# A change to a kernel

A Trainium2 kernel in raw Bass for eight cores. Each change is traced through the code before it is run; then its result is given, and at the end why.

## The inputs

From the reference program:

~~~python
D_MODEL = 2048
BATCH = 2
SEQ = 4096
DEPTH = 1
HEAD_DIM = 128
N_HEADS_DIL = 8
D_DIL = N_HEADS_DIL * HEAD_DIM
DIL_PATTERNS = ((128, 1), (512, 4), (2048, 16))
BLOCK = 128
N_GROUPS_SG = 4
SG_CHUNK = 128
SG_GROUP_DIM = 128
D_SG = N_GROUPS_SG * SG_GROUP_DIM
N_HEADS_MEM = 4
D_MEM_ATTN = N_HEADS_MEM * HEAD_DIM
N_MEM = 256
D_MIX = D_DIL + D_SG + D_MEM_ATTN
D_IN_PROJ = 3 * D_DIL + 2 * D_SG + D_MEM_ATTN
N_BUCKETS = 32
MAX_DISTANCE = 2048
D_FF = -(-(8 * D_MODEL) // (3 * 256)) * 256
DEEPNORM_ALPHA = (2 * DEPTH) ** 0.25
DEEPNORM_BETA = (8 * DEPTH) ** -0.25
LN_EPS = 1e-5
kernel_name = "hybrid_dilated_sgmlp_memxattn_deepnorm_block"
def setup_inputs(seed: int = 0) -> dict:
    key = jax.random.key(seed)
    ks = jax.random.split(key, 20)
    n = jax.random.normal
    f32 = jnp.float32
    return {
        "x": n(ks[0], (BATCH, SEQ, D_MODEL), f32),
        "mem": n(ks[1], (BATCH, N_MEM, D_MODEL), f32),
        "w_in": n(ks[2], (DEPTH, D_MODEL, D_IN_PROJ), f32) * D_MODEL ** -0.5,
        "rel_bias": n(ks[3], (N_BUCKETS, N_HEADS_DIL), f32) * 0.5,
        "sg_ln_g": 1.0 + 0.02 * n(ks[4], (DEPTH, D_SG), f32),
        "sg_ln_b": 0.02 * n(ks[5], (DEPTH, D_SG), f32),
        "w_spatial": n(ks[6], (DEPTH, N_GROUPS_SG, SG_CHUNK, SG_CHUNK), f32) * SG_CHUNK ** -0.5,
        "b_spatial": 1.0 + 0.02 * n(ks[7], (DEPTH, N_GROUPS_SG, SG_CHUNK), f32),
        "w_mem_kv": n(ks[8], (DEPTH, D_MODEL, 2 * D_MEM_ATTN), f32) * D_MODEL ** -0.5,
        "w_out": n(ks[9], (DEPTH, D_MIX, D_MODEL), f32) * (D_MIX ** -0.5 * DEEPNORM_BETA),
        "ln1_g": 1.0 + 0.02 * n(ks[10], (DEPTH, D_MODEL), f32),
        "ln1_b": 0.02 * n(ks[11], (DEPTH, D_MODEL), f32),
        "w_gate": n(ks[12], (DEPTH, D_MODEL, D_FF), f32) * D_MODEL ** -0.5,
        "w_up": n(ks[13], (DEPTH, D_MODEL, D_FF), f32) * D_MODEL ** -0.5,
        "w_down": n(ks[14], (DEPTH, D_FF, D_MODEL), f32) * (D_FF ** -0.5 * DEEPNORM_BETA),
        "ln2_g": 1.0 + 0.02 * n(ks[15], (DEPTH, D_MODEL), f32),
        "ln2_b": 0.02 * n(ks[16], (DEPTH, D_MODEL), f32),
    }
~~~

## The kernel

This version passes the check below. Parts that the changes do not touch are left out, as marked.

~~~python
import contextlib
import math
import numpy as np
import concourse.bass as bass
import concourse.mybir as mybir
from concourse.bass_utils import run_bass_kernel_spmd
F32 = mybir.dt.float32
BF16 = mybir.dt.bfloat16
AF = mybir.ActivationFunctionType
ALU = mybir.AluOpType
K = 1024
NF = 44
ALPHA = float(2.0 ** 0.25)
SCALE = float(128.0 ** -0.5)
# ... lines 15 to 21 left out
KA = list(range(8, 16)) + list(range(7))
KB = KA + [7]
# ... lines 24 to 27 left out
OWN_T = list(range(16, 24))
HALO_T = list(range(15, -1, -1))
V_ORDER = [(p, t) for p in range(4) for t in OWN_T] + [(p, t) for p in range(4) for t in HALO_T]
V_SEQ = {pt: n for n, pt in enumerate(V_ORDER)}
def head_units(h):
    units = [("r1", i) for i in range(4)] + [("r4", i) for i in range(4)] + [("r16", i) for i in range(4)]
# ... lines 34 to 51 stand in the diff
    for h in range(8):
        for u in head_units(h):
            key = (h,) + u
            if u[0] != "mem":
                st_of[key] = st_n % 2
                st_prev[key] = st_last.get(st_n % 2)
                st_last[st_n % 2] = key
                st_n += 1
            slots = []
            for _ in range(2 if u[0] == "mem" else 1):
                slots.append(pt_n % 4)
                pt_n += 1
            pt_of[key] = slots
            pt_prev[key] = [pt_last.get(s) for s in slots]
            for s in slots:
                pt_last[s] = key
# ... lines 68 to 70 left out
def build_program():
    nc = bass.Bass("TRN2", target_bir_lowering=False)
    def din(name, shape):
        return nc.dram_tensor(name, shape, F32, kind="ExternalInput")
# ... lines 75 to 113 left out
    ocatT = A("ocatT", [128, 16, 1024], BF16, 96 * K)
    ring = [A(f"ring{i}", [128, 16, 256], BF16, (128 + 8 * i) * K) for i in range(4)]
    def headset(b, off):
        return dict(QT=A(f"QT{b}", [128, 1024], BF16, off), Q16=A(f"QS{b}", [128, 16, 64], BF16, off + 2 * K),
                    KN=A(f"KN{b}", [128, 1536], BF16, off + 4 * K), KH=A(f"KH{b}", [128, 16, 128], BF16, off + 7 * K),
                    KO=A(f"KO{b}", [128, 16, 64], BF16, off + 11 * K))
# ... lines 120 to 126 left out
    acc = A("acc", [128, 2, 1024], F32, 187 * K)
# ... lines 128 to 155 left out
    woc = [A(f"woc{c}", [128, 16, 512], BF16, 16 * c * K) for c in range(4)]
# ... lines 157 to 181 left out
    def Yc(c):
        return Y0[:, :, :] if c == 0 else Y1[:, c - 1, :, :] if c < 5 else Y5[:, :, :]
    def Yt(c, t):
        return Yc(c)[:, t, :] if c < 6 else Yr[t % 4][:, (c - 6) * 256:(c - 5) * 256]
    def xtile(k, t):
        if t < 16:
# ... lines 188 to 195 stand in the diff
        return halo + own if h == 7 else own + halo
    def by_dve(name):
        if name[0] == "v":
            return V_SEQ[name[1:]] % 2 == 0
        if name[0] == "km":
            return name[1] % 2 == 0
        if name[0] == "vm":
            return name[2] % 2 == 0
        return name[0] in ("ko", "kh") and name[2] in ((0,) if name[0] == "ko" else (3, 1))
    with contextlib.ExitStack() as st:
# ... lines 206 to 208 left out
        full = [sem(f"full{b}") for b in range(8)]
# ... lines 210 to 229 left out
        rdm_ready, rden, normed = sem("rdm_ready"), sem("rden"), sem("normed")
        ln1_var, ln1_std, x1_piece, xb_piece = sem("ln1_var"), sem("ln1_std"), sem("x1_piece"), sem("xb_piece")
        ln2_var, ln2_std, y_piece = sem("ln2_var"), sem("ln2_std"), sem("y_piece")
        dve_step, act_step = sem("dve_step"), sem("act_step")
        PS = {}
        def bank(name):
            return psf[PS[name][0]]
        def wait_full(e, name):
            e.wait_ge(full[PS[name][0]], PS[name][1])
        def wait_free(e, name):
            e.wait_ge(free[PS[name][0]], PS[name][1])
        p_nth, p_n = {}, [0] * 4
        for h in range(8):
            for u in head_units(h):
# ... lines 244 to 247 left out
        with nc.Block() as block:
            @block.tensor
            def _(e):
                def begin(name):
                    n = len(PS)
                    PS[name] = (n % 8, n // 8 + 1)
                    if n >= 8:
                        e.wait_ge(free[n % 8], n // 8)
                    return psf[n % 8]
                GT = [(g, tb) for g in range(4) for tb in range(2)]
                for g, tb in GT:
                    begin(("u", g, tb))
                for s in range(9):
                    e.wait_ge(p0_in[s], 32)
                    if s < 8:
                        for k in KS[s]:
                            for g, tb in GT:
                                e.matmul(bank(("u", g, tb))[:, :], lhsT=uw[:, k, g * 128:(g + 1) * 128],
                                         rhs=xTo[:, k, tb * 512:(tb + 1) * 512], start=(k == 0), stop=False)
                    else:
                        for g, tb in GT:
                            for k in KS[s]:
                                ins = e.matmul(bank(("u", g, tb))[:, :], lhsT=uw[:, k, g * 128:(g + 1) * 128],
                                               rhs=xTo[:, k, tb * 512:(tb + 1) * 512], start=False, stop=(k == 15))
                            ins.then_inc(full[PS["u", g, tb][0]], 1)
                def group(name, lhs, rhs, width=512, n=16):
                    ps = begin(name)
                    for k in range(n):
                        ins = e.matmul(ps[:, 0:width], lhsT=lhs(k), rhs=rhs(k), start=(k == 0), stop=(k == n - 1))
                    ins.then_inc(full[PS[name][0]], 1)
                for pi in range(2):
# ... lines 279 to 281 left out
                    if pi == 0:
                        e.wait_ge(consts, 3)
                        for r in range(3):
                            ps = begin(("rel", r))
                            e.matmul(ps[:, 0:384], lhsT=relrep[:, :, :].rearrange("p a h -> p (a h)"), rhs=ohs[:, r, :],
                                     start=True, stop=True).then_inc(full[PS["rel", r][0]], 1)
                def v_group(p, t):
                    group(("v", p, t), lambda k: xtile(k, t), lambda k: ring[p][:, k, :], 256)
                def mix_group(i):
                    g, half = i // 2, i % 2
                    pv = begin(("mix", i))[:, :].rearrange("p (c i) -> p c i", i=128)
                    e.wait_ge(vln_ready, 4 * half + 4)
                    for ch in range(4):
                        ins = e.matmul(pv[:, ch, :], lhsT=vln[:, 4 * half + ch, g * 128:(g + 1) * 128], rhs=wsTm[:, g, :],
                                       start=True, stop=True)
                    ins.then_inc(full[PS["mix", i][0]], 1)
                for p in range(4):
# ... lines 299 to 301 left out
                    for j, t in enumerate(OWN_T):
# ... lines 303 to 331 left out
                def qk_feed(h):
                    e.wait_ge(ring_in[h % 2], 16 * (h // 2 + (2 if h % 2 == 0 else 3)))
                    sl = ring[h % 2]
                    for name in qk_names(h):
                        c0 = 0 if name[0] == "q" else 128
                        ps = begin(name)
                        for k in range(16):
                            rhs = xTh[:, name[2], k, :] if name[0] == "kh" else xTo[:, k, name[2] * 512:(name[2] + 1) * 512]
                            ins = e.matmul(ps[:, :], lhsT=sl[:, k, c0:c0 + 128], rhs=rhs, start=(k == 0), stop=(k == 15))
                            if k == 15:
                                ins.then_inc(full[PS[name][0]], 1)
                            yield
                def wo0_feed():
# ... lines 345 to 360 stand in the diff
                    if kind == "mem":
                        hm, tb = i // 2, i % 2
                        wait_free(e, ("qm", hm, tb))
                        if i == 0:
                            wait_free(e, ("km", 3))
                            wait_free(e, ("km", 2))
                        for m in range(2):
                            e.matmul(begin(("ms", i, m))[:, :], lhsT=KmT[:, hm, m * 128:(m + 1) * 128],
                                     rhs=ocatT[:, 12 + hm, tb * 512:(tb + 1) * 512],
# ... lines 370 to 378 stand in the diff
                        for j in range(4):
                            c = 4 * i + j
                            e.matmul(sh[:, j, :], lhsT=KH[:, c, :], rhs=Q16[:, c, :], start=True, stop=True)
                        for a in range(2):
                            c = 4 * i + 2 * a
                            ins = e.matmul(so[:, a, :], lhsT=KO[:, c:c + 2, :].rearrange("p c i -> p (c i)"),
                                           rhs=Q16[:, c:c + 2, :].rearrange("p c i -> p (c i)"), start=True, stop=True)
                    else:
                        sv = ps[:, :].rearrange("p (b t q) -> p b t q", b=2, t=2, q=128)
                        for blk in range(2):
                            n = 2 * i + blk if kind == "r1" else blk
                            if kind == "r1":
                                kcur, kprev = KN[:, 512 + 128 * n:640 + 128 * n], KN[:, 384 + 128 * n:512 + 128 * n]
                                qs = QT[:, 128 * n:128 * n + 128]
                            else:
                                kcur, kprev = cols(KN, i + 512 * (n + 1), 4, 128), cols(KN, i + 512 * n, 4, 128)
                                qs = cols(QT, i + 512 * n, 4, 128)
                            e.matmul(sv[:, blk, 0, :], lhsT=kcur, rhs=qs, start=True, stop=True)
                            ins = e.matmul(sv[:, blk, 1, :], lhsT=kprev, rhs=qs, start=True, stop=True)
                    ins.then_inc(full[PS["S", h, kind, i][0]], 1)
                def weighted(h, kind, i):
                    if kind == "mem":
                        hm = i // 2
                        pa, pb = pt_of[h, "mem", i]
                        bd, bn = begin(("md", i)), begin(("mn", i))
# ... lines 404 to 409 left out
                        e.matmul(bd[:, :], lhsT=vones[:, VOWN, :], rhs=pTt[pb][:, :], start=False,
                                 stop=True).then_inc(full[PS["md", i][0]], 1)
                        e.matmul(bn[:, :], lhsT=Vm[:, 0, hm * 128:(hm + 1) * 128], rhs=pTt[pa][:, :], start=True, stop=False)
                        e.matmul(bn[:, :], lhsT=Vm[:, 1, hm * 128:(hm + 1) * 128], rhs=pTt[pb][:, :], start=False,
                                 stop=True).then_inc(full[PS["mn", i][0]], 1)
# ... lines 415 to 417 left out
                    ps = begin(("pv", h, kind, i))
                    ov = ps[:, :].rearrange("p (a q) -> p a q", a=2)
                    if i == 0:
                        if kind == "r1":
# ... lines 422 to 427 left out
                    if kind == "r16":
# ... lines 429 to 436 left out
                        ins = e.matmul(ov[:, 1, :], lhsT=vones[:, V16A, :], rhs=pt[:, 0:256], start=False, stop=True)
                    else:
                        for blk in range(2):
                            if kind == "r1":
# ... lines 441 to 446 left out
                            num, den = ov[:, 0, blk * 128:(blk + 1) * 128], ov[:, 1, blk * 128:(blk + 1) * 128]
                            e.matmul(num, lhsT=Vt[:, vcur, :], rhs=pc, start=True, stop=False)
                            e.matmul(num, lhsT=Vt[:, vprev, :], rhs=pp, start=False, stop=True)
                            e.matmul(den, lhsT=vones[:, VOWN, :], rhs=pc, start=True, stop=False)
                            ins = e.matmul(den, lhsT=vones[:, valid, :], rhs=pp, start=False, stop=True)
# ... lines 452 to 472 stand in the diff
                                   start=(j == 0), stop=(j == 15))
                    if j == 15:
                        ins.then_inc(full[PS["wo", t, c][0]], 1)
                def transposes(t):
                    e.wait_ge(xb_piece, 3 * t + 3)
                    for half in range(2):
                        pb = begin(("tr", t, half))[:, :].bitcast(BF16)
                        for kk in range(8):
                            k = half * 8 + kk
                            ins = e.transpose(out=pb[:, kk * 128:(kk + 1) * 128], in_=xb[t % 2][:, k * 128:(k + 1) * 128],
                                              identity=identb[:, :])
                        ins.then_inc(full[PS["tr", t, half][0]], 1)
                def wo_c0(t):
                    ps = begin(("wo0b", t))
                    e.matmul(ps[:, :], lhsT=ocatT[:, 7, t * 128:(t + 1) * 128], rhs=woc[0][:, 7, :],
                             start=True, stop=True).then_inc(full[PS["wo0b", t][0]], 1)
                for t in range(8):
                    if t == 0:
                        held = {}
                        for c in range(1, 4):
                            e.wait_ge(wo_in[c], 32)
                            held[c] = begin(("wo", 0, c))
                            for j in range(15):
                                wo_mm(c, 0, held[c], j)
                        e.wait_ge(normed, 8)
                        wo_c0(0)
                        wo_mm(1, 0, held[1], 15)
                    else:
                        wo_c0(t)
                        ps = begin(("wo", t, 1))
                        for j in range(16):
                            wo_mm(1, t, ps, j)
                    if t >= 2:
                        transposes(t - 2)
                    for c in (2, 3):
                        if t == 0:
                            wo_mm(c, 0, held[c], 15)
                        else:
                            ps = begin(("wo", t, c))
                            for j in range(16):
                                wo_mm(c, t, ps, j)
                transposes(6)
                for n, (f, tb) in enumerate(GU_ORDER):
# ... lines 516 to 532 left out
            def _(e):
                steps = 0
                for g in range(4):
                    for tb in range(2):
                        name = ("u", g, tb)
                        wait_full(e, name)
                        e.activation(out=uT[:, g, tb * 512:(tb + 1) * 512], in_=bank(name)[:, :],
                                     func=AF.Gelu_apprx_tanh).then_inc(free[PS[name][0]], 1)
                for pi in range(2):
                    for t in range(8):
                        name = ("vg", pi, t)
                        wait_full(e, name)
                        e.activation(out=vg[:, t, pi * 256:(pi + 1) * 256], in_=bank(name)[:, 0:256],
                                     func=AF.Gelu_apprx_tanh).then_inc(free[PS[name][0]], 1)
                def v_evac(p, t):
# ... lines 548 to 554 left out
                    e.copy(out=vst[n % NVST][:, :], in_=bank(name)[:, 0:256]).then_inc(free[PS[name][0]], 1)
                for p in range(4):
                    for j, t in enumerate(OWN_T):
# ... lines 558 to 571 left out
                for h in (1, 3):
                    name = ("km", h)
                    wait_full(e, name)
                    e.copy(out=KmT[:, h, :], in_=bank(name)[:, 0:256]).then_inc(free[PS[name][0]], 1)
# ... lines 576 to 580 left out
                for pi in range(2):
                    name = ("vm", pi, 1)
                    wait_full(e, name)
                    e.copy(out=Vm[:, 1, pi * 256:(pi + 1) * 256], in_=bank(name)[:, 0:256]).then_inc(free[PS[name][0]], 1)
# ... lines 585 to 590 left out
                def qk_evac(name):
                    kind, h, tb = name
                    if kind != "q" and by_dve(name):
                        return
                    H = hs[h % 2]
                    ps = bank(name)
                    wait_full(e, name)
                    by_16 = ps[:, :].rearrange("p (i c) -> p c i", c=16)
                    if kind == "q":
                        e.mul(out=H["QT"][:, tb * 512:(tb + 1) * 512], in_=ps[:, :], mul=SCALE)
                        ins = e.mul(out=H["Q16"][:, :, 32 * tb:32 * tb + 32], in_=by_16, mul=SCALE)
                    elif kind == "ko":
                        e.copy(out=H["KN"][:, 512 + tb * 512:1024 + tb * 512], in_=ps[:, :])
                        ins = e.copy(out=H["KO"][:, :, 32 * tb:32 * tb + 32], in_=by_16)
                    else:
                        ins = e.copy(out=H["KH"][:, :, 32 * tb:32 * tb + 32], in_=by_16)
                    ins.then_inc(free[PS[name][0]], 1)
                def free_probabilities(key):
                    for was in pt_prev[key]:
                        if was is not None:
                            wait_full(e, ("mn", was[2]) if was[1] == "mem" else ("pv",) + was)
                def exps(h, kind, i):
                    key = (h, kind, i)
                    free_probabilities(key)
                    if kind == "mem":
                        for m in range(2):
                            name = ("ms", i, m)
                            wait_full(e, name)
                            e.activation(out=pTt[pt_of[key][m]][:, :], in_=bank(name)[:, :],
                                         func=AF.Exp).then_inc(free[PS[name][0]], 1)
                        return
                    s = pt_of[key][0]
                    if key == (0, "r1", 0):
                        for b in range(NVST):
                            e.wait_ge(vst_out[b], 16 * 8)
                    wait_free(e, ("S",) + key)
                    e.activation(out=pTt[s][:, :], in_=stt[st_of[key]][:, :], func=AF.Exp).then_inc(p_ready[s], 1)
                def weighted_evac(h, kind, i):
                    if kind == "mem":
                        wait_full(e, ("md", i))
                        if i >= 1:
                            wait_free(e, ("mn", i - 1))
                        e.activation(out=rdm[:, :], in_=bank(("md", i))[:, :], func=AF.Ln).then_inc(free[PS["md", i][0]], 1)
                        wait_free(e, ("md", i))
                        e.activation(out=rdm[:, :], in_=rdm[:, :], func=AF.Exp, scale=-1.0).then_inc(rdm_ready, 1)
                    elif kind == "r1" and i % 2 == 1:
                        name = ("pv", h, kind, i)
                        wait_full(e, name)
                        if h >= 1:
# ... lines 640 to 665 stand in the diff
                    for i, (cs, src) in enumerate(((slice(0, 512), xc0[:, t, :]), (slice(512, 1280), xr[t % 3][:, 0:768]),
                                                   (slice(1280, 2048), xr[t % 3][:, 768:1536]))):
                        e.wait_ge(x1_piece, 3 * t + i + 1)
                        e.copy(out=xb[t % 2][:, cs], in_=src).then_inc(xb_piece, 1)
                def transposed(t):
                    for half in range(2):
                        name = ("tr", t, half)
                        wait_full(e, name)
                        e.copy(out=x1T[:, half * 8:half * 8 + 8, t * 128:(t + 1) * 128],
                               in_=bank(name)[:, :].bitcast(BF16).rearrange("p (k d) -> p k d", d=128)).then_inc(free[PS[name][0]], 1)
# ... lines 676 to 685 left out
                for n, (f, tb) in enumerate(GU_ORDER):
# ... lines 687 to 690 left out
                    e.activation(out=sgt[tb][:, :], in_=bank(name)[:, :], func=AF.Silu).then_inc(free[PS[name][0]], 1)
# ... lines 692 to 697 left out
            def _(e):
                steps = 0
                e.memset(relx[32:33, :], -30000.0).then_inc(dve_step, 1)
                steps += 1
# ... lines 702 to 704 left out
                e.wait_ge(dve_step, steps)
# ... lines 706 to 709 left out
                for r in range(3):
                    name = ("rel", r)
                    wait_full(e, name)
                    e.tensor_copy(out=gsb[:, r, :], in_=bank(name)[:, 0:384]).then_inc(free[PS[name][0]], 1)
                def v_evac(p, t):
# ... lines 715 to 721 left out
                    e.tensor_copy(out=vst[n % NVST][:, :], in_=bank(name)[:, 0:256]).then_inc(free[PS[name][0]], 1)
                for p in range(4):
                    for j, t in enumerate(OWN_T):
                        v_evac(p, t)
                        if p < 2 and j % 2 == 1:
# ... lines 727 to 731 left out
                            steps += 1
                            e.wait_ge(dve_step, steps)
                            e.bn_aggr(out=mv[:, 0:2], in_=stats_b[:, c, :]).then_inc(dve_step, 1)
                            steps += 1
                            e.wait_ge(dve_step, steps)
# ... lines 737 to 740 left out
                            e.wait_ge(dve_step, steps)
# ... lines 742 to 744 left out
                            e.wait_ge(dve_step, steps)
# ... lines 746 to 765 left out
                for h in (0, 2):
                    name = ("km", h)
                    wait_full(e, name)
                    e.tensor_copy(out=KmT[:, h, :], in_=bank(name)[:, 0:256]).then_inc(free[PS[name][0]], 1)
                for t in HALO_T:
                    v_evac(1, t)
                for pi in range(2):
                    name = ("vm", pi, 0)
                    wait_full(e, name)
                    e.tensor_copy(out=Vm[:, 0, pi * 256:(pi + 1) * 256], in_=bank(name)[:, 0:256]).then_inc(free[PS[name][0]], 1)
# ... lines 776 to 780 left out
                def qk_evac(name):
                    kind, h, tb = name
                    if kind == "q" or not by_dve(name):
                        return
                    H = hs[h % 2]
                    ps = bank(name)
                    wait_full(e, name)
                    by_16 = ps[:, :].rearrange("p (i c) -> p c i", c=16)
                    if kind == "ko":
                        e.tensor_copy(out=H["KN"][:, 512 + tb * 512:1024 + tb * 512], in_=ps[:, :])
                        ins = e.tensor_copy(out=H["KO"][:, :, 32 * tb:32 * tb + 32], in_=by_16)
                    else:
                        if tb == 3:
                            e.tensor_copy(out=H["KN"][:, 0:512], in_=ps[:, :])
                        ins = e.tensor_copy(out=H["KH"][:, :, 32 * tb:32 * tb + 32], in_=by_16)
                    ins.then_inc(free[PS[name][0]], 1)
                def add_bias(h, kind, i):
                    if kind == "mem":
                        return
                    key = (h, kind, i)
                    name = ("S",) + key
                    if i == 0:
                        if kind == "r1":
                            e.wait_ge(t1_in, 16 * (h + 1))
                        elif kind == "r4":
                            e.wait_ge(t4_in, 16 * (h + 1))
                        else:
                            e.wait_ge(t16_in, 48 * (h + 1))
                    if key == (0, "r1", 0):
                        for b in range(NVST):
                            e.wait_ge(vst_out[b], 16 * 8)
                    wait_full(e, name)
                    was = st_prev[key]
                    if was is not None:
                        e.wait_ge(p_ready[pt_of[was][0]], p_nth[was])
                    s, ps = stt[st_of[key]], bank(name)
                    if kind == "r16":
                        e.tensor_tensor(out=s[:, 0:256].rearrange("p (j i) -> p j i", i=64),
                                        in0=ps[:, 0:256].rearrange("p (j i) -> p j i", i=64),
                                        in1=T16h[:, :].unsqueeze(1).broadcast_to([128, 4, 64]), op=ALU.add)
                        ins = e.tensor_tensor(out=s[:, 256:512].rearrange("p (a q) -> p a q", q=128),
                                              in0=ps[:, 256:512].rearrange("p (a q) -> p a q", q=128),
                                              in1=T16o[:, :].unsqueeze(1).broadcast_to([128, 2, 128]), op=ALU.add)
                    else:
                        T = T1 if kind == "r1" else T4
                        ins = e.tensor_tensor(out=s[:, :].rearrange("p (b j) -> p b j", b=2),
                                              in0=ps[:, :].rearrange("p (b j) -> p b j", b=2),
                                              in1=T[:, :].unsqueeze(1).broadcast_to([128, 2, 256]), op=ALU.add)
                    ins.then_inc(free[PS[name][0]], 1)
                def weighted_evac(h, kind, i):
                    if kind == "mem":
                        name = ("mn", i)
                        hm, tb = i // 2, i % 2
                        wait_full(e, name)
                        e.wait_ge(rdm_ready, i + 1)
                        e.tensor_tensor(out=ocatT[:, 12 + hm, tb * 512:(tb + 1) * 512], in0=bank(name)[:, :], in1=rdm[:, :],
                                        op=ALU.mult).then_inc(free[PS[name][0]], 1)
                        return
                    name = ("pv", h, kind, i)
                    ps = bank(name)
                    if kind == "r1":
                        if i % 2 == 1:
                            return
                        wait_full(e, name)
                        if h >= 1:
                            e.wait_ge(normed, h)
                        ins = e.tensor_copy(out=acc[:, :, 256 * i:256 * i + 256], in_=ps[:, :].rearrange("p (a q) -> p a q", a=2))
                    elif kind == "r4":
                        wait_full(e, name)
                        if i == 0:
                            wait_free(e, ("pv", h, "r1", 2))
                            wait_free(e, ("pv", h, "r1", 3))
                            wait_free(e, ("pv", h, "r1", 1))
                        to = acc[:, :, i:i + 4 * 255 + 1:4]
                        ins = e.tensor_tensor(out=to, in0=ps[:, :].rearrange("p (a q) -> p a q", a=2), in1=to, op=ALU.add)
                    else:
                        wait_full(e, name)
                        if i == 0:
                            wait_free(e, ("pv", h, "r4", 3))
                        to = acc[:, :, :].rearrange("p a (i c) -> p a c i", c=16)[:, :, 4 * i:4 * i + 4, :]
                        ins = e.tensor_tensor(out=to, in0=ps[:, :].rearrange("p (a c i) -> p a c i", a=2, i=64), in1=to, op=ALU.add)
                    ins.then_inc(free[PS[name][0]], 1)
                def head_norm(h):
                    e.wait_ge(rden, h + 1)
                    e.tensor_tensor(out=ocatT[:, h, :], in0=acc[:, 0, :], in1=acc[:, 1, :], op=ALU.mult).then_inc(normed, 1)
                def wo0_evac(t):
                    name = ("wo0", t)
                    wait_full(e, name)
                    if t == 0:
                        e.wait_ge(xc0_in, 16)
                    e.scalar_tensor_tensor(out=xc0[:, t, :], in0=xc0[:, t, :], scalar=ALPHA, in1=bank(name)[:, :],
# ... lines 872 to 896 stand in the diff
                    wait_full(e, name)
                    wait_free(e, ("wo0", t))
                    e.tensor_tensor(out=xc0[:, t, :], in0=bank(name)[:, :], in1=xc0[:, t, :],
                                    op=ALU.add).then_inc(free[PS[name][0]], 1)
                    wait_free(e, name)
                    e.bn_stats(out=stats_c[:, t, 0, :], in_=xc0[:, t, :])
                def wo_evac(t, c):
# ... lines 904 to 908 left out
                    e.scalar_tensor_tensor(out=ap, in0=ap, scalar=ALPHA, in1=bank(name)[:, :], op0=ALU.mult,
# ... lines 910 to 912 left out
                def ln1_norm(t, steps):
# ... lines 914 to 916 left out
                    steps += 1
                    e.wait_ge(dve_step, steps)
# ... lines 919 to 921 left out
                    for ap, cs in ((xc0[:, t, :], slice(0, 512)), (xr[t % 3][:, 0:768], slice(512, 1280)),
# ... lines 923 to 925 left out
                        steps += 1
                        e.wait_ge(dve_step, steps)
                        e.scalar_tensor_tensor(out=ap, in0=ap, scalar=mv[:, 2:3], in1=ln1b[:, cs], op0=ALU.mult,
                                               op1=ALU.add).then_inc(x1_piece, 1)
                    return steps
                for t in range(8):
                    wo0b_evac(t)
                    wo_evac(t, 1)
                    if t >= 1:
                        steps = ln1_norm(t - 1, steps)
                    wo_evac(t, 2)
                    wo_evac(t, 3).then_inc(dve_step, 1)
                    steps += 1
                    e.wait_ge(dve_step, steps)
                    e.bn_aggr(out=mv_c[:, t, 0:2], in_=stats_c[:, t, :, :].rearrange("p c s -> p (c s)")).then_inc(dve_step, 1)
                    steps += 1
                    e.wait_ge(dve_step, steps)
                    e.tensor_scalar_add(out=mv_c[:, t, 2:3], in0=mv_c[:, t, 1:2], scalar1=LN_EPS).then_inc(ln1_var, 1)
                steps = ln1_norm(7, steps)
                for f, tb in GU_ORDER:
# ... lines 946 to 948 left out
                    e.tensor_tensor(out=hT_ap(f, slice(tb * 512, (tb + 1) * 512)), in0=bank(name)[:, :], in1=sgt[tb][:, :],
                                    op=ALU.mult).then_inc(free[PS[name][0]], 1)
                def ln2_norm(t, steps):
# ... lines 952 to 954 left out
                    steps += 1
                    e.wait_ge(dve_step, steps)
                    if t == 0:
                        e.wait_ge(ln2_in, 32)
                    for ap, lo, n in ((Y1[:, :, t, :], 256, 4), (Y5[:, t:t + 1, :], 1280, 1), (Y0[:, t:t + 1, :], 0, 1),
# ... lines 960 to 964 left out
                        steps += 1
                        e.wait_ge(dve_step, steps)
# ... lines 967 to 969 left out
                for c, t in DN_ORDER:
# ... lines 971 to 981 left out
                    ins = e.bn_stats(out=stats_d[:, t, c, :], in_=ap)
                    if c == 7:
                        ins.then_inc(dve_step, 1)
                        steps += 1
                        e.wait_ge(dve_step, steps)
                        e.bn_aggr(out=mv_d[:, t, 0:2], in_=stats_d[:, t, :, :].rearrange("p c s -> p (c s)")).then_inc(dve_step, 1)
                        steps += 1
                        e.wait_ge(dve_step, steps)
                        e.tensor_scalar_add(out=mv_d[:, t, 2:3], in0=mv_d[:, t, 1:2], scalar1=LN_EPS).then_inc(ln2_var, 1)
                        if t >= 1:
                            steps = ln2_norm(t - 1, steps)
                steps = ln2_norm(7, steps)
            @block.gpsimd
            def _(e):
# ... lines 996 to 1038 left out
                for h in range(6):
                    wait_full(e, qk_names(h)[-1])
                    cast(ring[h % 2][:, :, :], piece(d_winqk, h + 2)).then_inc(ring_in[h % 2], 16)
                def load_wo(c):
                    v = d_wout.ap()[c].rearrange("p (k c) -> p k c", c=512)
                    for i in range(2):
                        cast(woc[c][:, 8 * i:8 * i + 8, :], v[:, 8 * i:8 * i + 8, :]).then_inc(wo_in[c], 16)
                wait_full(e, ("kh", 7, 0))
# ... lines 1047 to 1053 left out
                e.wait_ge(normed, 8)
# ... lines 1055 to 1076 left out
            def _(e):
# ... lines 1078 to 1121 left out
                for h in range(7):
                    wait_full(e, ("pv", h, "r1", 3))
                    load_V1(h + 1)
                    wait_full(e, ("pv", h, "r4", 3))
                    load_V4(h + 1)
                    wait_full(e, ("pv", h, "r16", 3))
                    load_V16(h + 1)
                wait_full(e, qk_names(7)[-1])
# ... lines 1130 to 1132 left out
                wait_full(e, ("S", 6, "r16", 3))
                load_xr(0)
                load_xr(1)
                e.wait_ge(normed, 8)
# ... lines 1137 to 1255 left out
~~~

## The check

Each version is built for the chip and then run in the instruction-level simulator with its race detector on. The run must end, and the outputs must be finite and agree with the reference within bounds. A version can fail by a data race, a semaphore race, a deadlock, NaN or inf, wrong values, a read of memory that it has not written, or a refusal by the build. The simulator fills memory that was never written with NaN and refuses most reads of bytes that still belong to an earlier tile.

## Change 1, to the kernel above

~~~diff
--- before.py
+++ after.py
@@ -34,18 +34,16 @@
     for j, i in enumerate(MEM_OF[h]):
         units.insert(6 + 4 * j, ("mem", i))
     return units
-def feed_plan(sizes, n):
-    left, pos, plan = sum(sizes), 0, []
-    ends = [sum(sizes[:g + 1]) for g in range(len(sizes))]
-    for i in range(n):
-        q = -(-left // (2 * (n - i)))
-        slots = []
-        for _ in range(2):
-            m = min(q, left)
-            slots.append((m, [g for g, e in enumerate(ends) if pos < e <= pos + m]))
-            pos, left = pos + m, left - m
-        plan.append(slots)
-    return plan
+LAG = 2
+SEQ = [(h,) + u for h in range(8) for u in head_units(h)]
+def feed_plan(groups, n):
+    left, pos, plan = len(groups), 0, []
+    end = {g: i for i, g in enumerate(groups)}
+    for i in range(2 * n):
+        m = -(-left // max(2 * n - 1 - i, 1))
+        plan.append((m, sorted((g for g, e in end.items() if pos <= e < pos + m), key=end.get)))
+        pos, left = pos + m, left - m
+    return [plan[2 * i:2 * i + 2] for i in range(n)]
 def unit_buffers():
     st_n = pt_n = 0
     st_of, pt_of, st_prev, pt_prev, st_last, pt_last = {}, {}, {}, {}, {}, {}
@@ -188,8 +186,17 @@
             return xTh[:, t // 4, k, (t % 4) * 128:(t % 4 + 1) * 128]
         return xTo[:, k, (t - 16) * 128:(t - 15) * 128]
     st_of, pt_of, st_prev, pt_prev = unit_buffers()
-    qk_plan = {h: feed_plan([16] * 8, len(head_units(h))) for h in range(7)}
-    wo_plan = feed_plan([15] * 8, 12)
+    plans = {h: feed_plan([g for g in range(8) for _ in range(16)], len(head_units(h))) for h in range(7)}
+    WO0 = ([(t, j) for t in range(3) for j in range(14)] + [(t, 14) for t in range(3)]
+           + [(t, j) for t in range(3, 8) for j in range(15)])
+    plans[7] = feed_plan([t for t, j in WO0], 12)
+    def slots_of(n):
+        h = SEQ[n][0]
+        return plans[h][n - sum(len(head_units(x)) for x in range(h))]
+    def unit_index(n):
+        return n - sum(len(head_units(x)) for x in range(SEQ[n][0]))
+    def head_ends(n):
+        return n + 1 == len(SEQ) or SEQ[n + 1][0] != SEQ[n][0]
     def qk_names(h):
         own = [("q", h, 0), ("q", h, 1), ("ko", h, 0), ("ko", h, 1)]
         halo = [("kh", h, 3), ("kh", h, 2), ("kh", h, 1), ("kh", h, 0)]
@@ -345,16 +352,16 @@
                     e.wait_ge(wo_in[0], 32)
                     e.wait_ge(mixed, 8)
                     wait_free(e, ("mn", 7))
-                    for t in range(8):
-                        ps = begin(("wo0", t))
-                        for j, k in enumerate(KA):
-                            if t == 0 and k == 6:
-                                e.wait_ge(normed, 7)
-                            ins = e.matmul(ps[:, :], lhsT=ocatT[:, k, t * 128:(t + 1) * 128], rhs=woc[0][:, k, :],
-                                           start=(j == 0), stop=(j == 14))
-                            if j == 14:
-                                ins.then_inc(full[PS["wo0", t][0]], 1)
-                            yield
+                    for t, j in WO0:
+                        ps = begin(("wo0", t)) if j == 0 else bank(("wo0", t))
+                        k = KA[j]
+                        if t == 0 and k == 6:
+                            e.wait_ge(normed, 7)
+                        ins = e.matmul(ps[:, :], lhsT=ocatT[:, k, t * 128:(t + 1) * 128], rhs=woc[0][:, k, :],
+                                       start=(j == 0), stop=(j == 14))
+                        if j == 14:
+                            ins.then_inc(full[PS["wo0", t][0]], 1)
+                        yield
                 def scores(h, kind, i):
                     H = hs[h % 2]
                     QT, KN, Q16, KH, KO = H["QT"], H["KN"], H["Q16"], H["KH"], H["KO"]
@@ -370,9 +377,15 @@
                                      start=True, stop=True).then_inc(full[PS["ms", i, m][0]], 1)
                         return
                     ps = begin(("S", h, kind, i))
-                    if i == 0:
-                        for name in qk_names(h):
+                    if kind == "r1" and i == 0:
+                        for name in (("q", h, 0), ("ko", h, 0), ("kh", h, 3)):
                             wait_free(e, name)
+                    if kind == "r1" and i == 2:
+                        wait_free(e, ("q", h, 1))
+                        wait_free(e, ("ko", h, 1))
+                    if kind == "r16" and i == 0:
+                        for tb in range(3):
+                            wait_free(e, ("kh", h, tb))
                     if kind == "r16":
                         sh = ps[:, 0:256].rearrange("p (j i) -> p j i", i=64)
                         so = ps[:, 256:512].rearrange("p (a q) -> p a q", q=128)
@@ -452,21 +465,19 @@
                     ins.then_inc(full[PS["pv", h, kind, i][0]], 1)
                 for _ in qk_feed(0):
                     pass
-                for h in range(8):
-                    units = head_units(h)
-                    feed = qk_feed(h + 1) if h < 7 else wo0_feed()
-                    plan = qk_plan[h] if h < 7 else wo_plan
-                    for i, u in enumerate(units):
-                        scores(h, *u)
-                        for _ in range(plan[i][0][0]):
-                            next(feed, None)
-                        if i >= 1:
-                            weighted(h, *units[i - 1])
-                        for _ in range(plan[i][1][0]):
-                            next(feed, None)
-                    weighted(h, *units[-1])
-                    for _ in feed:
-                        pass
+                feed = None
+                for n, u in enumerate(SEQ):
+                    if unit_index(n) == 0:
+                        feed = qk_feed(u[0] + 1) if u[0] < 7 else wo0_feed()
+                    scores(*u)
+                    for _ in range(slots_of(n)[0][0]):
+                        next(feed, None)
+                    if n >= LAG:
+                        weighted(*SEQ[n - LAG])
+                    for _ in range(slots_of(n)[1][0]):
+                        next(feed, None)
+                for u in SEQ[-LAG:]:
+                    weighted(*u)
                 def wo_mm(c, t, ps, j):
                     k = KB[j]
                     ins = e.matmul(ps[:, :], lhsT=ocatT[:, k, t * 128:(t + 1) * 128], rhs=woc[c][:, k, :],
@@ -640,26 +651,28 @@
                             e.wait_ge(normed, h)
                         e.copy(out=acc[:, :, 256 * i:256 * i + 256],
                                in_=bank(name)[:, :].rearrange("p (a q) -> p a q", a=2)).then_inc(free[PS[name][0]], 1)
+                def finish(n, steps):
+                    h = SEQ[n][0]
+                    weighted_evac(*SEQ[n])
+                    if head_ends(n):
+                        wait_free(e, ("pv", h, "r16", 3))
+                        e.activation(out=acc[:, 1, :], in_=acc[:, 1, :], func=AF.Ln).then_inc(act_step, 1)
+                        steps += 1
+                        e.wait_ge(act_step, steps)
+                        e.activation(out=acc[:, 1, :], in_=acc[:, 1, :], func=AF.Exp, scale=-1.0).then_inc(rden, 1)
+                    return steps
                 for name in qk_names(0):
                     qk_evac(name)
-                for h in range(8):
-                    units = head_units(h)
-                    for i, u in enumerate(units):
-                        exps(h, *u)
-                        if h < 7:
-                            for g in qk_plan[h][i][0][1]:
-                                qk_evac(qk_names(h + 1)[g])
-                        if i >= 1:
-                            weighted_evac(h, *units[i - 1])
-                        if h < 7:
-                            for g in qk_plan[h][i][1][1]:
-                                qk_evac(qk_names(h + 1)[g])
-                    weighted_evac(h, *units[-1])
-                    wait_free(e, ("pv", h, "r16", 3))
-                    e.activation(out=acc[:, 1, :], in_=acc[:, 1, :], func=AF.Ln).then_inc(act_step, 1)
-                    steps += 1
-                    e.wait_ge(act_step, steps)
-                    e.activation(out=acc[:, 1, :], in_=acc[:, 1, :], func=AF.Exp, scale=-1.0).then_inc(rden, 1)
+                for n, u in enumerate(SEQ):
+                    exps(*u)
+                    for s in range(2):
+                        if u[0] < 7:
+                            for g in slots_of(n)[s][1]:
+                                qk_evac(qk_names(u[0] + 1)[g])
+                        if s == 0 and n >= LAG:
+                            steps = finish(n - LAG, steps)
+                for n in range(len(SEQ) - LAG, len(SEQ)):
+                    steps = finish(n, steps)
                 def ln1_copies(t):
                     if t >= 2:
                         wait_full(e, ("tr", t - 2, 1))
@@ -872,25 +885,21 @@
                                            op0=ALU.mult, op1=ALU.add).then_inc(free[PS[name][0]], 1)
                 for name in qk_names(0):
                     qk_evac(name)
-                for h in range(8):
-                    units = head_units(h)
-                    for i, u in enumerate(units):
-                        add_bias(h, *u)
-                        if h > 0 and i == 1:
-                            head_norm(h - 1)
-                        for g in (qk_plan[h] if h < 7 else wo_plan)[i][0][1]:
+                for n, u in enumerate(SEQ):
+                    h = u[0]
+                    add_bias(*u)
+                    if h > 0 and unit_index(n) == LAG:
+                        head_norm(h - 1)
+                    for s in range(2):
+                        for g in slots_of(n)[s][1]:
                             if h < 7:
                                 qk_evac(qk_names(h + 1)[g])
                             else:
                                 wo0_evac(g)
-                        if i >= 1:
-                            weighted_evac(h, *units[i - 1])
-                        for g in (qk_plan[h] if h < 7 else wo_plan)[i][1][1]:
-                            if h < 7:
-                                qk_evac(qk_names(h + 1)[g])
-                            else:
-                                wo0_evac(g)
-                    weighted_evac(h, *units[-1])
+                        if s == 0 and n >= LAG:
+                            weighted_evac(*SEQ[n - LAG])
+                for u in SEQ[-LAG:]:
+                    weighted_evac(*u)
                 head_norm(7)
                 def wo0b_evac(t):
                     name = ("wo0b", t)
~~~

### Trace

1. The hunks, in order.
- Hunk 1: `feed_plan` takes a group list; `LAG = 2` and `SEQ`, a flat unit list, are added.
- Hunk 2: `plans`, `WO0`, `slots_of`, `unit_index` and `head_ends`; `plans[7]` spreads `WO0` over 12 units.
- Hunk 3: `wo0_feed` follows `WO0`; it opens PSUM banks ("wo0", t) and waits on `normed`.
- Hunk 4: the `scores` waits on `free` for q, ko and kh are split among r1/0, r1/2 and r16/0.
- Hunk 5: the PE main loop runs `weighted` two units late, across heads.
- Hunk 6: on ACT, `finish` and the lagged loop (acc, `act_step`, `rden`).
- Hunk 7: the DVE lagged loop; `head_norm(h-1)` moves to unit index 2.

2. `feed_plan` for heads 0 to 6. There are 128 entries, and a head has 12 units plus its mem units. The divisor is `max(2 * n - 1 - i, 1)`, so at i = 2n-2 it is 1 and everything left is taken; the last slot gets 0. `end` keeps the last index of each group, and the filter `pos <= e < pos + m` puts each group's evacuation in the slot where its last matmul is issued. All 128 matmuls are issued by slot 0 of the last unit, so the removed drain `for _ in feed` loses nothing.

3. The split score waits. r1 units 0 and 1 read `QT` columns 0 to 511 and `KN` columns 384 to 1023: q0, ko0 and kh3 (`KN[:, 0:512]` is written at tb == 3). r1 units 2 and 3 reach `QT` 512 to 1023 and `KN` 1024 to 1535: q1 and ko1, awaited at i == 2. r4 comes later on the same queue, so those waits cover it. r16 reads `KH`, `Q16` and `KO`; kh0 to kh2 are awaited at i == 0. Each read has its wait.

4. Does lag 2 overrun the probability slots? Mem units sit at positions 6 and 10, so three consecutive units hold at most one mem unit and 2+1+1 = 4 slots. `exps(n)` therefore reuses nothing younger than unit n-3, and `free_probabilities` waits for `full` of its pv (or mn). PE issues `weighted(n-3)` at unit n-1, before `scores(n)`. That wait can always be met.

5. Does `acc` survive the lag? At unit 1 of head h, DVE evacuates the previous head's r16/3. ACT then runs `finish` for it and raises `rden` to h. At unit 2 DVE does `add_bias`, `head_norm(h-1)` and then `weighted_evac(h, r1, 0)`, which waits `normed` >= h. ACT's r1/1 evacuation at unit 3 waits the same count. The orders agree.

6. `WO0` and `plans[7]`. The total is 42 + 3 + 75 = 120 entries over 24 slots. Sizes: ceil(120/23) = 6, ceil(114/22) = 6, ceil(108/21) = 6, ceil(102/20) = 6, ceil(96/19) = 6, then 90/18 = 5, 85/17 = 5, 80/16 = 5. Cumulative ends are 6, 12, 18, 24, 30, 35, 40, 45. Entries 42, 43 and 44 are j = 14 of t = 0, 1, 2, so they fall in slot 7, which is the second slot of unit 3. Openings (j == 0) are entries 0, 14 and 28: slots 0, 2 and 4, that is, the first slots of units 0, 1 and 2.

7. Three wo0 banks thus stay open. Can the round robin come back to one of them before it is closed? The allocator is `PS[name] = (n % 8, n // 8 + 1)` with `e.wait_ge(free[n % 8], n // 8)`. Let b be the number of `S(7, r1, 0)` in `begin` order. Head 7 has 12 plan entries and hence no mem units, and the last two units of head 6 are r16/2 and r16/3. PE order:
- unit 0: S0 = b, wo0/0 = b+1, pv(6, r16, 2) = b+2
- unit 1: S1 = b+3, wo0/1 = b+4, pv(6, r16, 3) = b+5
- unit 2: S2 = b+6, wo0/2 = b+7, pv(7, r1, 0) = b+8
- unit 3: S3 = b+9, taken by `ps = begin(("S", h, kind, i))` at the head of `scores`.

pv(7, r1, 0) reuses the bank of S0, which `add_bias` frees. S3 reuses the bank of b+1, which is wo0/0.

8. What frees wo0/0? Only `wo0_evac(0)` on DVE, through `.then_inc(free[PS[name][0]], 1)`, after `wait_full(e, name)`. That `full` is raised on `if j == 14: ins.then_inc(full[PS["wo0", t][0]], 1)`, entry 42. By step 6 entry 42 belongs to slot 7, issued after `scores` of unit 3 and after `weighted` of unit 1 of head 7. Before S3 PE has issued 40 entries at most: 14 of t = 0, 14 of t = 1 and 12 of t = 2.

9. Could the wait be met otherwise? `free[bank]` gets one increment per use, and `n // 8` counts every earlier use, wo0/0 included. Each of the other names in the window has its own bank, so no other increment can replace the missing one. PE is one instruction stream, and the wait stands in front of entry 42. The Trainium skill's PSUM and TensorE pages say matmuls start and complete in program order, only LDWEIGHTS being pulled ahead, so entry 42 cannot overtake the wait.

10. Is there an earlier obstacle in head 7? The feed's first step waits `mn` 7. The last mem unit of head 6 or before sits at position 10 or earlier of at least 13 units, and its `weighted` comes two units later, still in that head. The `normed` >= 7 wait would be satisfied by DVE at unit 2, but PE never reaches it. The gpsimd call that loads `woc[0]` is left out; it does not affect the cycle.

11. The rest stops behind it. DVE completes `add_bias` of unit 2, `head_norm(6)` and the evacuation of pv(7, r1, 0), then waits for `full` of S3. ACT waits in `exps` of unit 3 for the `free` of S3.

12. Weighing: the lag, the slots, the split waits and `acc` hold up. The cycle is fixed by counts and not by timing: S3 needs wo0/0's bank, and wo0/0's last matmul lies behind S3 on the same queue. The run is expected to stop in head 7, unit 3, as a deadlock.

Verdict before the run: it deadlocks (chance of passing: 4 in 100).

### Result

The version deadlocked.

~~~text
DeadlockException: Deadlock detected!
simulate(): machine quiescent with 5 timeline(s) still parked — deadlock:
  Core 0: DVE waits for PE, PE waits for ACT, ACT waits for DVE.
  Core 0: DVE is stuck at I-14076 (EventSemaphore, just before kernel.py:839): full2 (Sem102) is 51 and must be >= 53. PE I-5210 (Matmult, kernel.py:410) would add 1, but comes 4 instructions after I-5206, where PE is stuck; 40 more instructions would add to it.
  Core 0: PE is stuck at I-5206 (EventSemaphore, just before kernel.py:409): free2 (Sem110) is 51 and must be >= 52. ACT I-12812 (TensorCopy, kernel.py:687) would add 1, but comes 74 instructions after I-12738, where ACT is stuck; 40 more instructions would add to it.
  Core 0: ACT is stuck at I-12738 (EventSemaphore, just before kernel.py:638): free2 (Sem110) is 51 and must be >= 53. DVE I-14078 (TensorTensor, kernel.py:839) would add 1, but comes 2 instructions after I-14076, where DVE is stuck; 40 more instructions would add to it.
  Core 0: PL is stuck at I-15198 (EventSemaphore, just before kernel.py:1006): normed (Sem209) is 7 and must be >= 8. DVE I-14150 (TensorTensor, kernel.py:878) would add 1, but comes 74 instructions after I-14076, where DVE is stuck.
  Core 0: SP is stuck at I-15677 (EventSemaphore, just before kernel.py:1146): normed (Sem209) is 7 and must be >= 8. DVE I-14150 (TensorTensor, kernel.py:878) would add 1, but comes 74 instructions after I-14076, where DVE is stuck.
~~~

## Trying a fix

Steps 7 and 8 found it: PE's `free2` at 51, needing 52, is S(7, r1, 3) wanting wo0/0's bank; DVE (`full2` 53) and ACT (`free2` 53) await S3. The repair must close wo0/0 before S3, keeping k = 6 late: postpone two groups, not three, in `WO0`.

~~~diff
--- before.py
+++ after.py
@@ -188,6 +188,6 @@
     st_of, pt_of, st_prev, pt_prev = unit_buffers()
     plans = {h: feed_plan([g for g in range(8) for _ in range(16)], len(head_units(h))) for h in range(7)}
-    WO0 = ([(t, j) for t in range(3) for j in range(14)] + [(t, 14) for t in range(3)]
-           + [(t, j) for t in range(3, 8) for j in range(15)])
+    WO0 = ([(t, j) for t in range(2) for j in range(14)] + [(t, 14) for t in range(2)]
+           + [(t, j) for t in range(2, 8) for j in range(15)])
     plans[7] = feed_plan([t for t, j in WO0], 12)
     def slots_of(n):
~~~

The total stays 120. Entries 28 and 29 fall in slot 4, after S2 and after pv(6, r16, 3), so `normed` can reach 7. DVE evacuates both banks in unit 2, before it waits for S3. wo0/2 opens at b+8 and S3 stays at b+9, on wo0/0's freed bank; later groups have one bank open. The risk is a race in head 7 or the tail, unreached so far, or in left-out loads. Chance of passing: 85 in 100.

The patched version passed the check.

The run confirms that the cycle is gone and that no later fault shows in head 7 or the tail; the patched version was not run on a chip. The patch cures the fault. It gives up the third postponed group, so PE's wait for `normed` 7 moves from slot 7 to slot 4, still later than before the change. By the bank count, `plans[7]` is another place to mend: with wo0/0 still opened in slot 0, entry 42 would have to fall in slot 4 or 5, after S2, which DVE needs before `head_norm(6)`, and before S3.

## Why change 1 failed

The rule is in the code: `begin` rotates eight banks and waits `e.wait_ge(free[n % 8], n // 8)`, so a group must be closed and evacuated before the eighth allocation after its own. Before the change each wo0 group ran unbroken over three slots of five, so it closed in time. On a chip the same PE wait could never be met: the Trainium skill's hang page names unsatisfiable semaphore waits as a cause of hangs.

The trace in hindsight. The trace's forecast was right. Steps 7 and 8 decided it: S3 reuses wo0/0's bank, and entry 42 lies behind S3.

One count in step 8 is false: "40 entries at most: 14 of t = 0, 14 of t = 1 and 12 of t = 2". Before S3 only slots 0 to 5 have run, which end at 35, so 14, 14 and 7. Step 9's "Each of the other names in the window has its own bank" is false too: pv(7, r1, 0) shares S0's bank, as step 7 says. Neither use touches wo0/0's bank, so the conclusion stands.

Step 4's mem positions and step 10's placing of the last mem unit lean on `MEM_OF`, which is left out. The first result confirms the parked engines of step 11 and `normed` at 7. For PE's wait the report names a later increment of `free2`, ACT's copy in `transposed`; the increment that is missing first is DVE's in `wo0_evac(0)`, as step 8 says. The patched version passed, so the check found no second fault behind the cycle.

To carry over. When a change keeps several accumulation groups open across a round-robin bank allocator, count the allocations between a group's opening and its closing matmul on the same queue. Reaching the group's own bank first is a deadlock.
